# A change to a kernel

A Trainium2 kernel in Tile. Each change is traced through the code before it is run; then its result is given, and at the end why.

## The inputs

From the reference program:

~~~python
D_MODEL = 1024
BATCH = 1
SEQ = 4096
DEPTH = 1
MIX_WIDTH = D_MODEL
A_WIDTH = MIX_WIDTH // 2
A_HEADS = 4
A_HEAD_DIM = A_WIDTH // A_HEADS
CHUNK = 128
CONV_K = 5
B_WIDTH = MIX_WIDTH - A_WIDTH
B_HEAD_DIM = 64
B_Q_HEADS = B_WIDTH // B_HEAD_DIM
B_KV_HEADS = 2
Q_PER_KV = B_Q_HEADS // B_KV_HEADS
WINDOW = 128
BLOCK = 128
N_BUCKETS = 32
MAX_DISTANCE = 128
EPS = 1e-6
NEG_INF = -1e30
IN_COLS = (2 * A_WIDTH + A_WIDTH + A_WIDTH + A_WIDTH + 4 * A_HEADS
           + B_WIDTH + 2 * B_KV_HEADS * B_HEAD_DIM + B_WIDTH)
kernel_name = 'hybrid_mlstm_swa_parallel_heads'
_drawn_inputs = setup_inputs
def setup_inputs(seed: int = 0) -> dict:
    key = jax.random.key(seed)
    ks = jax.random.split(key, 12)
    f32 = jnp.float32
    x = jax.random.normal(ks[0], (BATCH, SEQ, D_MODEL), f32)
    norm_w = 1.0 + 0.02 * jax.random.normal(ks[1], (DEPTH, D_MODEL), f32)
    w_in = jax.random.normal(ks[2], (DEPTH, D_MODEL, IN_COLS), f32) * (D_MODEL ** -0.5)
    conv_w = jax.random.normal(ks[3], (DEPTH, CONV_K, 2 * A_WIDTH), f32) * (CONV_K ** -0.5)
    conv_b = 0.02 * jax.random.normal(ks[4], (DEPTH, 2 * A_WIDTH), f32)
    ig_b = 0.1 * jax.random.normal(ks[5], (DEPTH, 2 * A_HEADS), f32)
    fg_b = (jnp.tile(jnp.linspace(3.0, 6.0, A_HEADS, dtype=f32), 2)[None, :]
            + 0.1 * jax.random.normal(ks[6], (DEPTH, 2 * A_HEADS), f32))
    gate_b = jnp.concatenate([ig_b, fg_b], axis=-1)
    mhn_w = 1.0 + 0.02 * jax.random.normal(ks[7], (DEPTH, A_WIDTH), f32)
    sink = 0.5 * jax.random.normal(ks[8], (DEPTH, B_Q_HEADS), f32)
    rel_bias = 0.5 * jax.random.normal(ks[9], (N_BUCKETS, B_Q_HEADS), f32)
    w_out = jax.random.normal(ks[10], (DEPTH, MIX_WIDTH, D_MODEL), f32) * (MIX_WIDTH ** -0.5)
    final_norm_w = 1.0 + 0.02 * jax.random.normal(ks[11], (D_MODEL,), f32)
    return {'x': x, 'norm_w': norm_w, 'w_in': w_in, 'conv_w': conv_w, 'conv_b': conv_b,
            'gate_b': gate_b, 'mhn_w': mhn_w, 'sink': sink, 'rel_bias': rel_bias,
            'w_out': w_out, 'final_norm_w': final_norm_w}
def setup_inputs(seed=0):
    import zlib
    import numpy as np
    out = dict(_drawn_inputs(seed))
    spreads = {}
    factors = {'norm_w': 3.337,
     'conv_b': 46.183,
     'mhn_w': 23.536,
     'sink': 64.0,
     'rel_bias': 3.081,
     'final_norm_w': 8.004}
    for name, (base, spread) in spreads.items():
        noise = np.random.default_rng([zlib.crc32(name.encode()), seed]).standard_normal(out[name].shape)
        drawn = base * np.exp(spread * noise) if base else spread * noise
        out[name] = jnp.asarray(drawn.astype(out[name].dtype))
    for name, factor in factors.items():
        out[name] = (out[name] * factor).astype(out[name].dtype)
    return out
~~~

## The kernel

This version passes the check below. Parts that the changes do not touch are left out, as marked.

~~~python
import math
from contextlib import ExitStack
import numpy as np
import concourse.bass as bass
import concourse.tile as tile
from concourse import mybir
from concourse.masks import make_identity
F32 = mybir.dt.float32
F32R = mybir.dt.float32r
BF16 = mybir.dt.bfloat16
AF = mybir.ActivationFunctionType
ALU = mybir.AluOpType
PSUM = bass.MemoryType.PSUM
DRAM = bass.MemoryType.DRAM
S = 4096
D = 1024
KT = 8
NH = 4
NCH = 32
EPS = 1e-6
BIG = 1e30
EV = 400
BUCKET_STARTS = [0, 1, 2, 3, 4, 5, 6, 7, 8, 12, 16, 23, 32, 46, 64, 91]
def f32(ap):
    return ap.bitcast(F32)
class Ctx:
    pass
def setup(nc, tc, A, es):
    c = Ctx()
    c.nc, c.tc, c.A, c.es = nc, tc, A, es
    c.cp = es.enter_context(tc.tile_pool(name="const", bufs=1))
    c.wp = es.enter_context(tc.tile_pool(name="wgt", bufs=12))
# ... lines 33 to 39 stand in the diff
    def psum(nb):
        if c.psum_es is not None:
            c.psum_es.close()
        c.psum_es = ExitStack()
        c.nb = nb
        pp.append(c.psum_es.enter_context(tc.tile_pool(name=f"psum{len(pp)}", bufs=1, space=PSUM, reuse_waits="tile")))
    c.psum = psum
    psum(nb)
    c.xT_d = dp.tile([KT // 2, 128, 4, S], F32, name="xT_d")
    c.at_d = dp.tile([NCH, 128, 512], F32, name="at_d")
    c.bv_d = dp.tile([8, 32, 512], F32, name="bv_d")
    c.m_d = dp.tile([2, NCH, NH, 128], F32, name="m_d")
    c.w_d = dp.tile([2, NCH, NH, 128], F32, name="w_d")
    c.q_d = dp.tile([NCH, 128, 512], F32, name="q_d")
    c.k_d = dp.tile([NCH, 128, 512], F32, name="k_d")
    c.kf_d = dp.tile([NCH, 128, 516], F32, name="kf_d")
    c.v_d = dp.tile([NCH, 128, 516], F32, name="v_d")
    c.cb_d = dp.tile([NCH, 128, 516], F32, name="cb_d")
    c.rs_d = dp.tile([16, 256], F32, name="rs_d")
    c.r_d = dp.tile([NCH, 2, 4, 128], F32, name="r_d")
    c.bt_d = dp.tile([4, 128, 2, 512], F32, name="bt_d")
    c.y_d = dp.tile([NCH, 128, KT, 128], F32, name="y_d")
    c.xo_d = dp.tile([NCH // 2, 2, 128, 4, 256], F32, name="xo_d")
    c.x0_d = dp.tile([2, 2, 128, 4, 256], F32, name="x0_d")
    c.wt_d = dp.tile([7, 2, 128, 2, 2, 512], F32, name="wt_d")
    c.ident = c.cp.tile([128, 128], F32, name="ident")
    make_identity(nc, c.ident)
    c.nw = c.cp.tile([128, KT], F32, name="nw")
    c.nhalf = c.cp.tile([128, 4], F32, name="nhalf")
    nc.gpsimd.memset(c.nhalf, -0.5)
    c.gbias = c.wp.tile([128, 512 + 4 * 320], F32, tag="w8", name="G")
    G = c.gbias[:, 0:512].rearrange("p (a b h n) -> p a b h n", a=2, b=2, h=NH)
    c.GI, c.GF = G[:, 0], G[:, 1]
    c.R = c.cp.tile([128, NCH, 2, 4], F32, name="R")
    c.dup = c.cp.tile([128, 4, 2, 128], F32R, tag="td", name="dup")
    return c
def xtile(c, shape, dt, name):
    return c.xp.tile(shape, dt, tag="x4", name=name)
def wtile(c, shape, name):
    return c.wp.tile(shape, F32R, tag="w8", name=name)
def stage(c, src, nk, ncol, name):
    st = xtile(c, [128, nk, ncol], F32, name)
    c.nc.sync.dma_start(st, src)
    return st
def load_split(c, dst_h, dst_l, src, k0, nk, ncol, name, scales=None, st=None):
    nc = c.nc
    st = stage(c, src, nk, ncol, name) if st is None else st
    for k in range(nk):
        s = (c.nw if scales is None else scales)[:, k0 + k:k0 + k + 1]
        nc.scalar.activation(dst_h[:, k, :], st[:, k, :], AF.Copy, scale=s)
        nc.vector.scalar_tensor_tensor(dst_l[:, k, :], st[:, k, :], s, f32(dst_h[:, k, :]),
                                       ALU.mult, ALU.subtract)
def win_src(c, k0, nk, c0, ncol):
    return c.A["w_in"][k0 * 128:(k0 + nk) * 128, c0:c0 + ncol].rearrange("(k p) n -> p k n", p=128)
def behind(c, ins):
    return c.tc.issue_after(ins.ins) if ins is not None else ExitStack()
def cost(w, f):
    f.cost = w
    return f
def interleave(fill, pieces):
    cum = np.cumsum([0.0] + [getattr(f, "cost", 1.0) for f in fill])
    done = 0
    for i, p in enumerate(pieces):
        while done < len(fill) and cum[done + 1] <= cum[-1] * i / len(pieces) + 1e-6:
            fill[done]()
            done += 1
        p()
    for f in fill[done:]:
        f()
def place(fill, pieces):
    cum = np.cumsum([0.0] + [getattr(f, "cost", 1.0) for f in fill])
    done = 0
    for at, p in sorted(pieces, key=lambda z: z[0]):
        while done < len(fill) and cum[done + 1] <= cum[-1] * at + 1e-6:
            fill[done]()
            done += 1
        p()
    for f in fill[done:]:
        f()
def three_k(nc, out, ops, first, last):
# ... lines 120 to 126 left out
def pass1(c):
    nc, tc, A = c.nc, c.tc, c.A
    NB = 16
    with ExitStack() as es:
# ... lines 131 to 196 left out
        def norm_rows(b, after=None):
# ... lines 198 to 210 left out
        def spread(b):
# ... lines 212 to 214 left out
            if b == 3:
                ps = c.ps("b", [128, 256], "rsp")
                for i in range(2):
                    nc.tensor.matmul(ps[:, i * 128:i * 128 + 128], RS3[0][:, i:i + 1].broadcast_to([128, 128]), c.ident,
                                     start=True, stop=True)
                LAST["rsb"] = nc.scalar.copy(RSB[b], ps)
# ... lines 221 to 285 left out
        def bias_tables():
            bps = c.ps("c", [128, 512], "bps")
# ... lines 288 to 304 left out
        KK, Q, V, XT, ST = {}, {}, {}, {}, {}
        def att_a(sl, g):
# ... lines 307 to 314 left out
            lo, hi = max(jl, 64 * half), min(jr, 320 + 64 * half)
            if g == 0:
                ST[sl] = []
            ps = ST[sl]
            ng, rs = c.NG[:, kv, n, :], c.R[:, n, kv, :]
            sp = c.ps("a", [128, 384], f"sp{sl}_{g}")
            qt = qb[kv * 2 + m][:, qc // 64 + half].rearrange("p z q -> p (z q)")
            for z in range(2):
                nc.tensor.matmul(sp[:, lo:hi], qt, kk[:, kv, z, col - 128 + lo:col - 128 + hi],
                                 start=(z == 0), stop=(z == 1))
            s = SB[(2 * sl + m) % 6][:, 256 * half + lo:256 * half + hi]
            nc.vector.tensor_tensor_reduce(out=s, in0=sp[:, lo:hi],
                                           in1=bias[0][:, kv * 2 + m, lo - 64 * half:hi - 64 * half],
                                           op0=ALU.add, op1=ALU.min, scale=-1.0,
                                           scalar=nsink[:, kv, half, m:m + 1], accum_out=ng[:, g:g + 1])
            ps.append(s)
            if g < 3:
                return
            for g in range(4):
                LAST["act"] = nc.scalar.activation(ps[g], ps[g], AF.Exp, scale=-1.0, bias=ng[:, g:g + 1],
                                                   accum_out=rs[:, g:g + 1])
        def sinks():
            for kv in range(2):
# ... lines 338 to 341 left out
                nc.vector.tensor_add(c.R[:, :, kv, :], c.R[:, :, kv, :], ng)
# ... lines 343 to 350 left out
        def att_t(sl, i):
            n = sl // 2
            ends = ((n > 0) * (0,) + (n < NCH - 1) * (1,))
            tp = c.ps("b", [128, 512], f"tp{sl}_{i}")
# ... lines 355 to 372 left out
        def att_o(sl, i):
            n, kv = sl // 2, sl % 2
            ends = ((n > 0) * (0,) + (n < NCH - 1) * (1,))
            if i == 0:
                OP[sl] = c.ps("c", [128, 512], f"op{sl}")
# ... lines 378 to 417 left out
        def transposes(b):
            xs = [x_in[2 * b], x_in[2 * b + 1]]
            XT[b] = []
            def unit(kk):
                tp = c.ps("pj", [128, 2, 256], f"xtp{b}_{kk}")
# ... lines 423 to 435 left out
        def kproj(b):
            R = {}
            def unit(k, j):
                if k == 0 and j == 0:
                    R["x"] = views(b)
                    R["p"] = c.ps("pj", [128, 256], f"kp{b}")
                (xh, xl), kp = R["x"], R["p"]
# ... lines 443 to 462 left out
        def vproj(b):
            R = {}
            def unit(i, k):
                n = 2 * b + i
                if k == 0:
                    R["x"] = views(b)
                    R[i] = c.ps("pj", [128, 2, 144], f"vp{n}")
                (xh, xl), vp = R["x"], R[i]
# ... lines 471 to 494 left out
        def qproj(b):
            R = {}
            Q[b] = []
            def unit(m, k, j):
                if k == 0 and j == 0:
                    R["x"] = views(b)
                    R[m] = c.ps("pj", [128, 256], f"qp{b}_{m}")
                (xh, xl), qp = R["x"], R[m]
# ... lines 503 to 538 left out
        def v2_units(ns):
            c.v2, T, R = {}, {}, {}
            def unit(n, k, j):
                if k == 0 and j == 0:
                    R[n] = c.ps("pj", [128, 512], f"v2p{n}")
# ... lines 544 to 548 left out
                nc.tensor.matmul(R[n], a, c.w2[0][k // 2][:, k % 2, m, :], start=(k == 0 and j == 0),
# ... lines 550 to 553 left out
                nc.scalar.copy(t[:, :, 0:128], R[n].rearrange("p (h d) -> p h d", h=NH))
# ... lines 555 to 683 left out
def gate2(c, wk):
    nc, tri = c.nc, c.tri
    gp = c.ps("b", [128, 4, 128], "gp")
# ... lines 687 to 701 left out
def gate3(c, wk):
    nc = c.nc
    cl, cm, a, b = c.g
    rp = c.ps("b", [1, 4, 128], "rp")
# ... lines 706 to 724 left out
def rnorm(c):
    nc = c.nc
    with behind(c, c.abv):
        nc.vector.reciprocal(c.R, c.R)
    tp = c.ps("b", [128, 2, 128], "rtp")
    for i in range(2):
        nc.tensor.transpose(tp[:, i, :], c.R[:, 16 * i:16 * i + 16].rearrange("p n a g -> p (n a g)"), c.ident)
# ... lines 732 to 735 left out
def gate4(c):
    nc = c.nc
    cl, cm, a, b, ml, dec, one = c.g
    mp = c.ps("b", [128, 4], "mp")
# ... lines 740 to 742 left out
    dp = c.ps("b", [128, 256], "dp")
# ... lines 744 to 763 left out
def gate5(c):
    nc = c.nc
    a, gt = c.g
    for i in (1, 0, 3):
        tp = c.ps("b", [128, 2, 128], f"tm{i}")
# ... lines 769 to 777 left out
def load_xt(c, b, off, name, k):
    nc = c.nc
    t0 = b * 512
    lo = max(t0 - off, 0)
    z = lo - (t0 - off)
# ... lines 783 to 785 left out
    nc.sync.dma_start(f32(t[:, :, z:]), c.xT_d[k // 2, :, 2 * (k % 2):2 * (k % 2) + 2, lo:t0 + 512])
# ... lines 787 to 791 left out
def pass2(c):
    nc, tc, A = c.nc, c.tc, c.A
    with ExitStack() as es:
# ... lines 795 to 809 left out
        nc.gpsimd.memset(C0, 0.0)
        CB, HL, XB = {NCH - 1: C0}, {}, {}
        c.late = {}
        VS, KTS, WV, KF, US = dict(c.v2), {}, {}, {}, {}
        def xv(b, k, lo, hi):
            if b < 7:
                return XB[b][k][:, 0, lo:hi], XB[b][k][:, 1, lo:hi]
            i, lo, hi = (14, lo, hi) if hi <= 258 else (15, lo - 256, hi - 256)
            t = c.x7[i][k // 2][:, k % 2]
            return t[:, 0, lo:hi], t[:, 1, lo:hi]
        def sunit(i):
            T = {}
            def load():
                T["u"] = xtile(c, [128, 4, 256], F32, f"u{i}")
                nc.gpsimd.dma_start(T["u"], c.xo_d[0, i])
            def sums():
                T["h"] = xtile(c, [128, 4, 256], F32R, f"uh{i}")
                nc.scalar.copy(T["h"], T["u"])
            def low():
                nc.gpsimd.dma_start(c.x0_d[i, 0], f32(T["h"]))
                nc.vector.tensor_tensor(out=T["u"].bitcast(F32R), in0=T["u"], in1=f32(T["h"]), op=ALU.subtract)
            return load, sums, low, lambda: nc.gpsimd.dma_start(c.x0_d[i, 1], T["u"])
        def wunit(z):
            t, g = divmod(z, 4)
            T = {}
            def store(x, a):
                nc.gpsimd.dma_start(c.wt_d[:, t // 2, :, t % 2, a, g * 128:g * 128 + 128].rearrange("i p f -> p i f"), x)
            def load():
                u = T["u"] = xtile(c, [128, 8, 128], F32, f"wu{t}_{g}")
                for k, sl in ((t, slice(0, 8, 7)), (t + 4, slice(4, 6))):
                    src = A["w_in"][k * 128:k * 128 + 128, 1536:2560].rearrange("p (e f) -> p e f", e=2)
                    nc.gpsimd.dma_start(u[:, sl, :], src[:, :, g * 128:g * 128 + 128])
            def sums():
                u = T["u"]
                for k, sl in ((t, slice(0, 8, 7)), (t + 4, slice(4, 6))):
                    nc.scalar.activation(u[:, sl, :], u[:, sl, :], AF.Copy, scale=c.nw[:, k:k + 1])
                nc.vector.tensor_sub(u[:, 2], u[:, 7], u[:, 0])
                nc.vector.tensor_sub(u[:, 1], u[:, 5], u[:, 2])
                nc.vector.tensor_sub(u[:, 3], u[:, 5], u[:, 7])
                nc.vector.tensor_sub(u[:, 6], u[:, 4], u[:, 1])
                h = T["h"] = xtile(c, [128, 7, 128], F32R, f"wh{t}_{g}")
                nc.scalar.copy(h, u[:, 0:7])
            def low():
                u, h = T["u"], T["h"]
                store(f32(h), 0)
                nc.vector.tensor_tensor(out=u[:, 0:7].bitcast(F32R), in0=u[:, 0:7], in1=f32(h), op=ALU.subtract)
            return load, sums, low, lambda: store(T["u"][:, 0:7], 1)
        def punit(b):
            T = {}
            def load():
                T["x"] = [xtile(c, [128, 4, 256], F32, f"xs{b}_{h}") for h in range(2)]
                T["r"] = xtile(c, [128, 256], F32, f"rs{b}")
                for h in range(2):
                    nc.gpsimd.dma_start(T["x"][h], A["xt"][b, :, 4 * h:4 * h + 4, :])
                nc.gpsimd.dma_start(T["r"], c.rs_d[b].partition_broadcast(128))
            def scale():
                for x in T["x"]:
                    nc.vector.tensor_tensor(out=x, in0=x, in1=T["r"].unsqueeze(1).broadcast_to([128, 4, 256]), op=ALU.mult)
            def store():
                for h in range(2):
                    nc.gpsimd.dma_start(c.xo_d[b, h], T["x"][h])
            return load, scale, lambda: block_sums(nc.vector, T["x"]), store
        UNITS = [lambda z=z: wunit(z) for z in range(16)]
        for b in range(3):
            UNITS.insert(4 * b, lambda b=b: punit(b))
        UNITS[12:12] = [lambda i=i: sunit(i) for i in range(2)]
        SIDE = {}
        def side(b):
            if not 0 < b < 7:
                return
            if b not in SIDE:
                SIDE[b] = [0, [UNITS.pop(0)() for _ in range(4 if b > 3 else 3)]]
            t = SIDE[b][0]
            SIDE[b][0] += 1
            for z, u in enumerate(SIDE[b][1]):
                for d, f in zip((0, 3, 4, 5), u):
                    if ((0, 0, 4, 6) if b > 3 else (0, 0, 3))[z] + d == t:
                        with behind(c, c.kfs):
                            f()
        def vproj(n):
# ... lines 890 to 896 stand in the diff
                nc.tensor.matmul(vp, a, wv[k // 2][:, k % 2, m, :], start=(k == 0 and j == 0),
                                 stop=(k == KT - 1 and j == 2))
                if k < KT - 1 or j < 2:
                    return
                vt = c.slot([128, NH, 129], F32, f"v2_{n}")
                nc.gpsimd.memset(vt[:, :, 128:129], 1.0)
                nc.scalar.copy(vt[:, :, 0:128], vp.rearrange("p (h d) -> p h d", h=NH))
                nc.sync.dma_start(c.v_d[n], vt.rearrange("p h d -> p (h d)"))
                VS[n] = vt
            return [(lambda k=k, j=j: unit(k, j)) for k in range(KT) for j in range(3)]
        def qkproj(b, m):
            w = wk_ if m >= 4 else wq
            h = m % 4
            cs = slice(h * 128, h * 128 + 128)
            parts = ((0, 258), (258, 514)) if b == 7 else ((0, 512),)
            R = {}
            def unit(lo, hi, k, j):
                if lo == 0 and k == 0 and j == 0:
                    R["U"] = c.slot([128, 516], F32, f"U{b}_{m}")
                if k == 0 and j == 0:
                    R["p"] = c.ps("pj", [128, 512], f"up{b}_{m}_{lo}")
                up, U = R["p"], R["U"]
                xh, xl = xv(b, k, lo, hi)
                a, x = ((1, xh), (0, xl), (0, xh))[j]
                nc.tensor.matmul(up[:, 0:hi - lo], w[k // 2][:, k % 2, a, cs], x, start=(k == 0 and j == 0),
                                 stop=(k == KT - 1 and j == 2))
                if k < KT - 1 or j < 2:
                    return
                nc.scalar.copy(U[:, lo:hi], up[:, 0:hi - lo])
                if hi != parts[-1][1]:
                    return
                if m == 4 and b:
                    HL[b] = wk.tile([128, 8, 4], F32, tag="hl", bufs=2, name=f"hl{b}")
                if b == 7:
                    nc.gpsimd.memset(U[:, 514:516], 0.0)
                else:
                    nc.gpsimd.tensor_copy(U[:, 512:516], HL[b + 1][:, m, :])
                if b:
                    nc.gpsimd.tensor_copy(HL[b][:, m, :], U[:, 0:4])
                cm = (h + 4) if m >= 4 else h
                acc = c.slot([128, 512], F32, f"qk{b}_{m}")
                c.ucopy = nc.scalar.activation(acc, U[:, 0:512], AF.Identity, bias=cb[:, cm:cm + 1], scale=cw[:, cm, 0:1])
                for t in range(1, 5):
                    nc.vector.scalar_tensor_tensor(acc, U[:, t:t + 512], cw[:, cm, t:t + 1], acc, ALU.mult, ALU.add)
                def finish():
                    th = c.slot([128, 512], F32, f"th{b}_{m}")
                    c.qth = nc.scalar.activation(th, acc, AF.Tanh)
                    nc.vector.scalar_tensor_tensor(acc, th, 1.0, acc, ALU.add, ALU.mult)
                    dst = c.k_d if m >= 4 else c.q_d
                    q = nc.gpsimd if b == 7 and m < 4 else nc.sync
                    q.dma_start(dst[4 * b:4 * b + 4, :, h * 128:h * 128 + 128].rearrange("n p t -> p n t"),
                                      acc.rearrange("p (n t) -> p n t", n=4))
                    if m >= 4:
                        KTS[b, h] = acc
                if m > 3 or m in (0, 3) and b:
                    c.late[m] = finish
                else:
                    finish()
            return [[[(lambda z=z: unit(*z)) for z in [(lo, hi, k, j) for j in range(3)]] for k in range(KT)]
                    for lo, hi in parts]
        def flat(parts):
            return [u for p in parts for k in p for u in k]
        def last_two(b):
            p2, p3 = qkproj(b, 2), qkproj(b, 3)
            out = flat(p2[:-1]) + flat(p3[:-1])
            for k in range(KT):
                out += p2[-1][k] + p3[-1][k]
                out.append(cost(0.0, lambda k=k: XB.setdefault(b - 1, []).append(load_xt(c, b - 1, 2, "xb", k))))
            return out
        def last_three():
            ps = [qkproj(7, m) for m in (1, 2, 3)]
            xb = lambda k: cost(0.0, lambda: XB.setdefault(6, []).append(load_xt(c, 6, 2, "xb", k)))
            out = [u for p in ps for u in flat(p[:-1])]
            out += [xb(k) for k in range(4)]
            for k in range(KT):
                out += [u for p in ps for u in p[-1][k]]
                if k % 2:
                    out.append(xb(4 + k // 2))
            return out
        def ktp(b, h):
            acc = KTS[b, h]
            tp = c.ps("b", [128, 4, 128], f"ktp{b}_{h}")
            for i in range(4):
                nc.tensor.transpose(tp[:, i, :], acc[:, i * 128:i * 128 + 128], c.ident)
            kt = [c.slot([128, 4, 128], F32R, f"kt{b}_{h}_{z}") for z in range(2)]
            c.kta = nc.scalar.copy(kt[0], tp)
            c.ktv = nc.vector.tensor_sub(kt[1], tp, f32(kt[0]))
            KTS[b, h] = kt
        def weigh(n):
            wh = xtile(c, [128, NH, 2, 129], F32R, f"wvh{n}")
            wl = xtile(c, [128, NH, 2, 129], F32R, f"wvl{n}")
            raw = xtile(c, [128, NH, 2, 129], F32, f"wvr{n}")
            for d in range(2):
                cc = n if d == 0 else NCH - 1 - n
                wcol = c.TM[:, 1, d, :].rearrange("p (h n) -> p h n", h=NH)[:, :, cc:cc + 1]
                (nc.gpsimd if d == 0 else nc.vector).tensor_tensor(
                    out=raw[:, :, d, :], in0=VS[n], in1=wcol.broadcast_to([128, NH, 129]), op=ALU.mult)
            nc.scalar.copy(wh, raw)
            nc.vector.tensor_sub(wl, raw, f32(wh))
            WV[n] = wh, wl
        def kvmm(n, hh):
            b, i = n // 4, n % 4
            C = CB[n]
            if hh == 0:
# ... lines 1001 to 1010 left out
            kv = c.ps("ab"[hh % 2], [128, 2, 129], f"kv{n}_{hh}")
# ... lines 1012 to 1138 left out
def gate_stream(c):
# ... lines 1140 to 1158 left out
    def pair(j):
# ... lines 1160 to 1194 left out
        def mm(i, k, a):
            if k == 0 and a == 0:
                P[i] = c.ps("pj", [128, 512], f"P{j}_{i}")
# ... lines 1198 to 1232 left out
def zunits(c, tiles, b, pairs=True):
# ... lines 1234 to 1236 left out
    R, nxt = {}, []
    def unit(pr, k, i):
        if k == 0:
            R[i] = c.ps("pk" if b and pr else "pj", [128, 512], f"zbp{b}_{2 * pr + i}")
        ps = R[i]
        g = 2 * pr + i
        w = wb[k // 2][:, k % 2, :, g * 128:g * 128 + 128]
        three_k(nc, ps, (w[:, 0, :], w[:, 1, :], xT[k][:, 0, :], xT[k][:, 1, :]), k == 0, k == KT - 1)
# ... lines 1245 to 1249 left out
        t, at = tiles(f"{b}_{g}")
        nc.sync.dma_start(at, c.at_d[4 * b:4 * b + 4, :, g * 128:g * 128 + 128].rearrange("n p t -> p n t"))
        tv = t.rearrange("p n t -> p (n t)")
        nc.scalar.activation(tv, ps, AF.Tanh, scale=0.5)
        nc.vector.scalar_tensor_tensor(tv, tv, 1.0, ps, ALU.add, ALU.mult)
# ... lines 1255 to 1261 left out
def pass3(c):
    nc, tc, A = c.nc, c.tc, c.A
    with ExitStack() as es:
        wk = c.p23
        c.psum({"pj": 3, "n": 2, "c": 1})
# ... lines 1267 to 1288 left out
        def scores(n):
            L = Ls[n]
            e = L["e"]
            sp = c.ps("c", [128, NH, 128], f"S{n}")
# ... lines 1293 to 1306 left out
        def heads(n, h):
            L, C = Ls[n], Ls[n]["cc"]
            i = h % 2
            if i == 0:
                NUM[n, h // 2] = c.ps("n", [128, 2, 512], f"num{n}_{h}")
# ... lines 1312 to 1346 left out
        def yout(n):
            hs = HS.pop(n)
            yp = c.ps("pj", [128, NH, 128], f"yp{n}")
# ... lines 1350 to 1442 left out
class OutPair:
# ... lines 1444 to 1498 left out
    def product(self, i, mid=None):
# ... lines 1500 to 1502 left out
        for lo, hi in ((0, 256), (256, 512)) if split else ((0, 512),):
            p = self.b[lo] = c.ps("pk" if i in (1, 3, 6) else "pj", [128, 512], f"o{i}_{j}_{lo}")[:, 0:hi - lo]
            for k in range(4):
                for z, m in ((1, 0), (0, 1), (0, 0)):
                    nc.tensor.matmul(p, a[:, z, k, :], w[k // 2][:, k % 2, m, lo:hi],
# ... lines 1508 to 1511 left out
    def evict(self, i, split):
# ... lines 1513 to 1519 left out
        if self.xl:
# ... lines 1521 to 1538 left out
            else:
                for lo in (0, 256):
                    self.dve = nc.vector.tensor_add(x21[:, lo:lo + 256], b[lo], x21[:, lo:lo + 256])
                    if lo == 0:
# ... lines 1543 to 1560 left out
def tail(c):
    nc, tc, A = c.nc, c.tc, c.A
    c.psum({"pk": 3, "pj": 5})
# ... lines 1564 to 1636 left out
        after = OutPair(c, wk, 1)
# ... lines 1638 to 1718 left out
~~~

## The check

Each version is built for the chip and then run in the instruction-level simulator with its race detector on. The run must end, and the outputs must be finite and agree with the reference within bounds. A version can fail by a data race, a semaphore race, a deadlock, NaN or inf, wrong values, a read of memory that it has not written, or a refusal by the build. The simulator fills memory that was never written with NaN and refuses most reads of bytes that still belong to an earlier tile. Tile gives a tile its slot at its first write; tiles of one tag take their slots in the order in which the code first writes them, while other ready work may be reordered; a deadlock over slots is found when the kernel is built.

## Change 1, to the kernel above

~~~diff
--- before.py
+++ after.py
@@ -33,7 +33,7 @@
     c.xp = es.enter_context(tc.tile_pool(name="xbuf", bufs=14))
     dp = es.enter_context(tc.tile_pool(name="dram", bufs=1, space=DRAM))
     pp = []
-    nb = {"pj": 3, "a": 2, "b": 2, "c": 1}
+    nb = {"pj": 2, "a": 2, "b": 2, "c": 2}
     c.ps = lambda tag, shape, name: pp[-1].tile(shape, F32, tag=tag, bufs=c.nb[tag], name=name)
     c.nb = nb
     c.psum_es = None
@@ -890,7 +890,7 @@
             b, i = n // 4, n % 4
             def unit(k, j):
                 if k == 0 and j == 0:
-                    US["v", n] = c.ps("pj", [128, 512], f"v2p{n}")
+                    US["v", n] = c.ps("c" if n % 2 else "pj", [128, 512], f"v2p{n}")
                 vp = US["v", n]
                 h, l = xv(b, k, 2 + i * 128, 130 + i * 128)
                 a, m = ((l, 0), (h, 1), (h, 0))[j]
~~~

### Trace

1. Hunk by hunk.
 - Hunk 1: the PSUM table `nb` becomes `{"pj": 2, "a": 2, "b": 2, "c": 2}`. It sizes the pool opened by `psum(nb)` in `setup`.
 - Hunk 2: pass 2's `vproj` takes its [128, 512] accumulator from tag "c" for odd `n` and from "pj" for even `n`.

2. Space. The old sum is 3+2+2+1 = 8 banks and the new one is 2+2+2+2 = 8. Every printed tile of tags "pj", "a", "b" and "c" is at most 512 fp32 per partition, one 2 KiB bank; the Trainium skill's PSUM page gives 8 such banks. Pass 3 calls `c.psum({"pj": 3, "n": 2, "c": 1})` and the tail `c.psum({"pk": 3, "pj": 5})`, so neither uses the new table. Space closes at exactly 8.

3. Does tag "c" exist where `vproj` runs? `c.ps` looks up `c.nb[tag]` in `pp[-1]`. The printed `c.psum` calls are in pass 3 and the tail, and `pass2` prints none, so `setup`'s pool serves. Lines 795 to 809 are left out. On what is printed, "c" has two banks there.

4. The new "c" operand. For n=27, `US["v", 27]` is written by 24 matmuls, 8 k by 3 j, with `start=(k == 0 and j == 0)` and `stop=(k == KT - 1 and j == 2)`. `nc.scalar.copy(vt[:, :, 0:128], vp.rearrange(...))` then reads it. For n=26 the same happens on "pj", for n=25 on "c". Shape and dtype are unchanged, TensorE writes PSUM and ScalarE reads it, both legal. The start matmul clears bits only in its own bank, and two live tiles never share one. The handle is keyed by `n`, so the conditional tag cannot mix tiles. Closed by `vp = US["v", n]`.

5. Pass 1 users of "c": `bps` in `bias_tables` and `OP[sl]` in `att_o`. Both had one bank and now have two, so they wait less. Their reuse is ordered by release of the tile, as is the handover to `vproj`.

6. Pass 1 users of "pj": `xtp`, `kp`, `vp`, `qp`, `v2p`. Apart from `xtp`, each group opens one tile at its k=0 and accumulates into it to the end. The order in which the lists are merged is left out, as is the number of `P[i]` tiles in `gate_stream`. No printed line shows a group requiring a third bank before the first can finish.

7. Pass 2, `last_two`. `out += p2[-1][k] + p3[-1][k]` holds two accumulators, m=2 and m=3, from k=0 to k=7. Two "pj" banks suffice.

8. Pass 2, `last_three`. The first parts (0, 258) run one after another. Then `out += [u for p in ps for u in p[-1][k]]` opens tiles m=1, m=2 and m=3 at k=0, all of tag "pj". With two slots, does m=3's k=0 matmul block for ever? Its slot needs m=1's k=7, j=2 matmul and the ScalarE copy into `U`, both later in the code.

9. Trace of that wait. Slots 0 and 1 go to m=1 and m=2; m=3's first write has no slot. The m=1 matmuls for k=1 read `w[k // 2]` and `c.x7[15][k // 2]`, neither written by m=3. They are ready work and may be placed ahead of the held first write. So m=1 runs k=1 to k=7, then `nc.scalar.copy(U[:, lo:hi], ...)` writes a `U` opened in the first part. That releases slot 0 and m=3 starts.

10. Can something between tie m=1 back to m=3? The `xb(4 + k // 2)` loads may wait for x tiles that m=3 still reads, and later x tiles may queue behind them. But m=1's remaining matmuls read block 7's tiles, not these loads for block 6. Its `acc` and `th` slots come after the PSUM copy and cannot hold back the bank's release. `behind` adds edges only to instructions already traced, and no `behind` wraps `unit`. No cycle closes on the printed lines; the cost is lost interleaving. The helper `c.slot` and the merging of pieces are left out.

11. Do the reordered groups stay correct? m=1, m=2 and m=3 write separate tiles; m=3 clears bits only after m=1's copy has released the bank. `HL` is touched by m=1, 2, 3 in separate columns `HL[b][:, m, :]`. Values are unchanged.

12. Even-n `vproj` and other `qkproj` tiles open one "pj" tile each in sequence. At worst they queue behind the triple.

13. Weighing. No race, illegal operand, bank overflow or changed arithmetic was found. The riskiest access is m=3's first write in `last_three`, with two slots for three interleaved groups; `US["v", n]` on "c" is minor. It closes because m=1's matmuls and its `nc.scalar.copy(U[:, lo:hi], up[:, 0:hi - lo])` depend on nothing of m=3. The forecast is a pass, with a slot deadlock at build as the remaining risk.

Verdict before the run: it passes the check (chance of passing: 69 in 100).

### Result

The version deadlocked.

~~~text
DeadlockException: Deadlock detected!
Tile up7_3_258_8847 (needed by I-8848, InstMatmult from kernel.py::921) is waiting for a slot of tag 'pj' of pool 'psum0' (bufs=2); all of that tag's slots are held by up7_1_258_8839, up7_2_258_8843.
Tile wvr28_8879 (needed by I-8880, InstTensorTensor from kernel.py::992) is waiting for a slot of tag 'x4' of pool 'xbuf' (bufs=14); all of that tag's slots are held by v2t29_7987, wvh29_8802, wvh30_8738, wvl29_8803, wvl30_8739, xT15_0_6784, xT15_1_6811, xT15_2_6843, xT15_3_6885, xb6_0_8825, xb6_1_8827, xb6_2_8829, xb6_3_8831, xb6_4_8873.
If the tiles on a line above must be live at the same time, raise bufs= for their tag or give some of them another tag.
  line 1715, in kernel: with tile.TileContext(nc, schedule_with_timeline_sim=True) as tc:
~~~

## Trying a fix

The first message line has `up7_3_258` waiting for "pj", whose two slots are held by `up7_1_258` and `up7_2_258`. `last_three` emits `[u for p in ps for u in p[-1][k]]`: at k=0 it opens m=1, 2 and 3, while m=1's last matmul and `nc.scalar.copy(U[:, lo:hi], ...)` come only at k=7. Three accumulators need three banks; `nb` cut "pj" from 3 to 2. The run refutes step 9's escape: m=1's later matmuls did not free its bank past the held write. The second line's `wvr28` and full 14-slot "x4" likely follow from this halt, since block 7's `xT15` tiles still await those matmuls. A repair that keeps this interleaving must supply a third bank within eight. Moving m=3's second part to "c" keeps both hunks; restoring three "pj" banks would exceed the space or undo the table.

~~~diff
--- before.py
+++ after.py
@@ -915,5 +915,5 @@
                     R["U"] = c.slot([128, 516], F32, f"U{b}_{m}")
                 if k == 0 and j == 0:
-                    R["p"] = c.ps("pj", [128, 512], f"up{b}_{m}_{lo}")
+                    R["p"] = c.ps("c" if b == 7 and m == 3 and lo else "pj", [128, 512], f"up{b}_{m}_{lo}")
                 up, U = R["p"], R["U"]
                 xh, xl = xv(b, k, lo, hi)
~~~

With m=3's second part on "c", the triple needs two "pj" banks and one "c" bank, and the total stays eight. The other "c" bank serves an odd `vproj` or another user in turn. `last_two` needs exactly two "pj" banks. The remaining risk is a left-out pass 2 stretch, such as a gate group, that also kept three "pj" tiles open and was hidden behind this halt. Arithmetic is unchanged, so a pass is more likely than not. Chance of passing: 77 in 100.

The patched version passed the check.

The run confirms that the slot shortage is gone and that eight banks suffice; it was a simulator check, not a run on a chip. The patch cures the fault for the check and keeps both hunks. It gives up part of the second "c" bank's freedom: m=3's second part now takes turns there with odd `vproj` tiles. That `wvr28` was only a consequence fits the pass, though no run tested it alone. Neither hunk was tested alone.

## Why change 1 failed

The deciding rule, borne out by the message and the pass: where an engine's instructions keep their written order, as PE's do in this kernel under `manual_schedule`, a tag needs as many slots as the code order has unfinished accumulators open at once, unless something is known to finish one earlier. Before the change, `"pj": 3` matched the three groups of `last_three` exactly, and nothing else protected them.

On a chip. The build stops while the instructions are being ordered, so no program exists and nothing reaches a chip.

The trace in hindsight. Steps 8 and 10 reached the exact place, and step 8 asked the right question. Step 9 closed it wrongly: "They are ready work and may be placed ahead of the held first write". That other ready work may be reordered was taken as a guarantee that m=1's remaining 21 matmuls overtake a stalled matmul on the same engine; nothing printed promised that.

Step 10's "No cycle closes" rested on the same assumption. Step 12's "At worst they queue behind the triple" falls with it, because the triple never ends. So does step 11's "m=3 clears bits only after m=1's copy has released the bank": in the changed version that copy never came to release the bank. Step 13 repeats the closure: that m=1's matmuls and copy depend on nothing of m=3 does not show that they are placed ahead of its stalled first write. It kept the slot deadlock only as a remaining risk. The bank total of step 2, the `vproj` operand of step 4 and the two tiles of `last_two` in step 7 hold, and the patched version relies on all three.

To carry over. When a change lowers a tag's `bufs`, count the accumulators that interleaved lists open before the first one is finished and evicted. Where the engine's order is fixed, as PE's is here by `manual_schedule`, do not count on later matmuls of the same engine overtaking a first write that waits for a slot.
